# A change to a kernel

A Trainium2 kernel in Tile for eight cores. Each change is traced through the code before it is run; then its result is given, and at the end why.

## The inputs

From the reference program:

~~~python
D_MODEL = 2048
BATCH = 1
SEQ = 1024
DEPTH = 1
MIX_W = D_MODEL
ATT_W = MIX_W // 2
HEAD_DIM = 128
N_ATT_HEADS = ATT_W // HEAD_DIM
CONV_W = MIX_W // 4
CONV_TAPS = 3
POOL_W = MIX_W - ATT_W - CONV_W
POOL_WINDOWS = (2, 4, 8, 16)
POOL_GROUP = POOL_W // len(POOL_WINDOWS)
Q_BLOCK = 128
LN_EPS = 1e-5
DEEPNORM_ALPHA = (2 * DEPTH) ** 0.25
DEEPNORM_BETA = (8 * DEPTH) ** -0.25
IN_WIDTHS = (ATT_W, ATT_W, ATT_W, ATT_W, N_ATT_HEADS,
             CONV_W, CONV_W, CONV_W, CONV_W, POOL_W, POOL_W)
IN_W = sum(IN_WIDTHS)
IN_SPLITS = tuple(sum(IN_WIDTHS[:i + 1]) for i in range(len(IN_WIDTHS) - 1))
kernel_name = "hybrid_fox_shortconv_pool_deepnorm"
_drawn_inputs = setup_float32
def setup_float32(seed: int = 0) -> dict:
    key = jax.random.key(0)
    ks = jax.random.split(key, 10)
    x = jax.random.normal(ks[0], (BATCH, SEQ, D_MODEL), jnp.float32)
    w_in = jax.random.normal(ks[1], (DEPTH, D_MODEL, IN_W), jnp.float32) * D_MODEL ** -0.5
    b_f = jax.random.uniform(ks[2], (DEPTH, N_ATT_HEADS), jnp.float32, 1.0, 4.0)
    conv_w = jax.random.normal(ks[3], (DEPTH, CONV_TAPS, CONV_W), jnp.float32) * CONV_TAPS ** -0.5
    pool_w = jax.random.normal(ks[4], (DEPTH, len(POOL_WINDOWS), POOL_GROUP, POOL_GROUP),
                               jnp.float32) * POOL_GROUP ** -0.5
    pool_scale = 1.0 + 0.1 * jax.random.normal(ks[5], (DEPTH, POOL_W), jnp.float32)
    w_out = jax.random.normal(ks[6], (DEPTH, MIX_W, D_MODEL), jnp.float32) * (
        MIX_W ** -0.5 * DEEPNORM_BETA)
    ln_g = 1.0 + 0.1 * jax.random.normal(ks[7], (DEPTH, D_MODEL), jnp.float32)
    ln_b = 0.02 * jax.random.normal(ks[8], (DEPTH, D_MODEL), jnp.float32)
    return {"x": x, "w_in": w_in, "b_f": b_f, "conv_w": conv_w, "pool_w": pool_w,
            "pool_scale": pool_scale, "w_out": w_out, "ln_g": ln_g, "ln_b": ln_b}
def setup_float32(seed=0):
    import zlib
    import numpy as np
    out = dict(_drawn_inputs(seed))
    spreads = {}
    factors = {'pool_scale': 4.361, 'ln_b': 2.873}
    for name, (base, spread) in spreads.items():
        noise = np.random.default_rng([zlib.crc32(name.encode()), seed]).standard_normal(out[name].shape)
        drawn = base * np.exp(spread * noise) if base else spread * noise
        out[name] = __import__('jax').numpy.asarray(drawn.astype(out[name].dtype))
    for name, factor in factors.items():
        out[name] = (out[name] * factor).astype(out[name].dtype)
    return out
def setup_inputs():
    return {k: jnp.asarray(v).astype(jnp.bfloat16) for k, v in setup_float32(0).items()}
~~~

## The kernel

This version passes the check below. Lines that stand in the diff are not repeated here, as marked.

~~~python
import numpy as np
import ml_dtypes
import concourse.bass as bass
import concourse.tile as tile
from concourse import mybir
BF = mybir.dt.bfloat16
F32 = mybir.dt.float32
ALU = mybir.AluOpType
ACTF = mybir.ActivationFunctionType
ALPHA = 2.0 ** 0.25
SCALE = 128 ** -0.5
NEG = -1.0e30
def input_shard_spec():
    return {}
def _tables():
    bf = ml_dtypes.bfloat16
    idt = np.arange(128)
    ident = np.eye(128, dtype=np.float32)
    upper = (idt[:, None] <= idt[None, :]).astype(np.float32)
    cb = np.concatenate([ident, upper, np.ones((128, 128), np.float32)], 1).astype(bf)
    mask = np.where(idt[None, :] <= idt[:, None], 0.0, NEG).astype(np.float32)
    group = (idt[:, None] % 32 == idt[None, :] % 32).astype(np.float32) * 0.25
    cf = np.concatenate([mask, group], 1).astype(np.float32)
    band = np.zeros((8, 128, 3, 128), np.float32)
    tp = idt[:, None]
    t = idt[None, :]
    for r in range(8):
        w = (2, 4, 8, 16)[r // 2]
        inw = (tp <= t) & (tp > t - w)
        band[r, :, 0] = inw / np.minimum(t + 1, w) - (tp == t)
        band[r, :, 1] = inw / float(w) - (tp == t)
        band[r, :, 2] = ((tp - 128) > t - w) / float(w)
    return cb, cf, band.reshape(8, 128, 384).astype(bf)
def kernel(tc, ins, outs):
    nc = tc.nc
    x, w_in, w_out = ins["x"], ins["w_in"], ins["w_out"]
    out = outs[0]
    cb_np, cf_np, band_np = _tables()
    cb_d = nc.inline_tensor(cb_np, name="cb_tab")
    cf_d = nc.inline_tensor(cf_np, name="cf_tab")
    band_d = nc.inline_tensor(band_np, name="band_tab")
    nc.scalar.preload_act_table_set("natural_log_exp_and_others")
    ps = nc.sync.partition_id()
    pa = nc.scalar.partition_id()
    w3 = w_in[0].rearrange("(k p) n -> p k n", p=128)
    with (
        tc.sbuf_pool(name="over", bufs=1) as ovp,
        tc.tile_pool(name="dr", bufs=1, space=bass.MemoryType.DRAM) as drp,
        tc.sbuf_pool(name="const", bufs=1) as cpool,
# ... lines 50 to 115 stand in the diff
        nat = cpool.tile([128, 8, 192], BF, name="nat")
# ... lines 117 to 195 stand in the diff
                hi = wp.tile([128, 1], BF, name="hi")
                nc.vector.tensor_copy(hi[:], nl[:])
                hif = wp.tile([128, 1], F32, name="hif")
# ... lines 199 to 208 stand in the diff
                if b == 0:
# ... lines 210 to 247 stand in the diff
                tg = wp.tile([128, 256], F32, name="tg", bufs=1)
                silu_div(tg[64:128], ec[64:128], a2[64:128, 0:256])
                o = p * 256
                nc.vector.tensor_mul(uT[64:128, o + 2:o + 258], a2[0:64, 0:256], c1[0:64, :])
                nc.vector.tensor_mul(tg[64:128], tg[64:128], c1[64:128, :])
                yc = wp.tile([128, 256], F32, name="yc", bufs=1)
                nc.vector.tensor_scalar(yc[64:128], uT[64:128, o:o + 256], cwf[64:128, 0:1], None, ALU.mult)
# ... lines 255 to 264 stand in the diff
                    c1 = min(nk, c0 + 512)
                    nc.tensor.matmul(s_ps[:, c0:c1], lhsT=qT[:, b * 128:(b + 1) * 128], rhs=kT[:, c0:c1], start=True, stop=True)
                s_sb = wp.tile([128, 1024], F32, name="ssb")
                mx = wp.tile([128, 2], F32, name="mx")
                if b > 0:
                    nc.vector.tensor_tensor_reduce(s_sb[:, 0:b * 128], s_ps[:, 0:b * 128], ncb[:, 0:b * 128], 1.0, NEG,
                                                   ALU.add, ALU.max, mx[:, 0:1])
                nc.vector.tensor_tensor_reduce(s_sb[:, b * 128:nk], s_ps[:, b * 128:nk], ncds[b][:], 1.0,
                                               mx[:, 0:1] if b > 0 else NEG, ALU.add, ALU.max, mx[:, 1:2])
                nm = wp.tile([128, 1], F32, name="nm")
                nc.vector.tensor_scalar(nm[:], mx[:, 1:2], -1.0, None, ALU.mult)
                pr = wp.tile([128, 1024], BF, name="pr")
                rs = wp.tile([128, 1], F32, name="rs")
                nc.scalar.activation(pr[:, 0:nk], s_sb[:, 0:nk], ACTF.Exp, bias=nm[:], accum_out=rs[:])
                rr = wp.tile([128, 1], F32, name="rr")
# ... lines 280 to 313 stand in the diff
                nc.vector.bn_stats(st[:], zt[:])
# ... lines 315 to 321 stand in the diff
                nc.vector.tensor_add(gs[:, 1:2], gs[:, 1:2], gs[:, 2:3])
                nc.vector.tensor_mul(gs[:, 3:4], gs[:, 0:1], gs[:, 0:1])
                nc.vector.tensor_sub(gs[:, 1:2], gs[:, 1:2], gs[:, 3:4])
                rstd = wp.tile([128, 1], F32, name="rstd")
                nc.scalar.activation(rstd[:], gs[:, 1:2], ACTF.Ln, bias=epst[:])
# ... lines 327 to 349 stand in the diff
~~~

## The check

Each version is built for the chip and then run in the instruction-level simulator with its race detector on. The run must end, and the outputs must be finite and agree with the reference within bounds. A version can fail by a data race, a semaphore race, a deadlock, NaN or inf, wrong values, a read of memory that it has not written, or a refusal by the build. The simulator fills memory that was never written with NaN and refuses most reads of bytes that still belong to an earlier tile. Tile gives a tile its slot at its first write; tiles of one tag take their slots in the order in which the code first writes them, while other ready work may be reordered; a deadlock over slots is found when the kernel is built. The race detector takes semaphore waits and drains, with what follows from them, as order. Queue order serves between TensorE's matmuls and transposes, except in the row-tile case below; on another engine it does not order a compute instruction's write after an earlier compute instruction's read, whatever the distance. It also counts as data races, when nothing orders them, two engines on one PSUM bank and 32-partition quadrant, reads included; two matmuls from different row tiles of one tiling mode into one bank and quadrant; and two Pool instructions in which different Q7 cores both read or both write the same 16 partitions, the cores being counted from each operand's start partition. A wait on an engine's compute instruction covers its earlier compute instructions. Most reads of SBUF or PSUM bytes last written under another tensor's name are refused, padding included.

## Change 1, to the kernel above

~~~diff
--- before.py
+++ after.py
@@ -50,66 +50,65 @@
         tc.sbuf_pool(name="work", bufs=2) as wp,
         tc.psum_pool(name="ps", bufs=1) as pp,
     ):
-        xT = [ovp.tile([128, 8, 16, 32], BF, name=f"xT{p}", offset=p * 8192) for p in range(4)]
-        yr = [cpool.tile([128, 8, 2, 32], BF, name=f"yr{p}") for p in range(4)]
-        og = [drp.tile([256, 2048], BF, name=f"og{p}") for p in range(4)]
+        yrA = [cpool.tile([128, 8, 32], BF, name=f"yrA{p}") for p in range(4)]
+        yrB = [cpool.tile([128, 8, 32], BF, name=f"yrB{p}") for p in range(4)]
+        ysA = [cpool.tile([128, 8, 32], BF, name=f"ysA{p}") for p in range(4)]
+        ysB = [cpool.tile([128, 8, 32], BF, name=f"ysB{p}") for p in range(4)]
+        og = [drp.tile([256, 2048], BF, name=f"og{p}") for p in range(3)]
+        ogs = cpool.tile([128, 8, 512], BF, name="ogs")
         xn = [cpool.tile([128, 16, 256], BF, name=f"xn{p}") for p in range(4)]
-        xsrc = cpool.tile([128, 4, 16, 32], BF, name="xsrc")
-        ysrc = [cpool.tile([128, 8, 2, 32], BF, name=f"ysrc{p}") for p in range(4)]
         osrc = [cpool.tile([128, 512], BF, name=f"osrc{p}") for p in range(4)]
-        xs = cpool.tile([128, 2048], BF, name="xs")
-        for p in range(4):
-            (eng, pid) = ((nc.sync, ps), (nc.scalar, pa))[p % 2]
-            eng.dma_start(out=xs[p * 32:(p + 1) * 32, :], in_=x[0, bass.ds(pid * 32 + p * 256, 32), :])
+        xs = [ovp.tile([128, 2048], BF, name=f"xs{b}", offset=b * 4096) for b in range(8)]
+        wpu = ovp.tile([128, 16, 128], BF, name="wpu", offset=32768)
+        wpuT = ovp.tile([128, 16, 128], BF, name="wpuT", offset=32768 + 4096)
+        wo = [ovp.tile([128, 8, 2048], BF, name="wo0", offset=0), ovp.tile([128, 8, 2048], BF, name="wo1", offset=32768)]
         cb = cpool.tile([128, 384], BF, name="cb")
-        nc.sync.dma_start(out=cb[:], in_=cb_d[:, :])
-        ident, upper, ones = cb[:, 0:128], cb[:, 128:256], cb[:, 256:384]
-        wpu = cpool.tile([128, 16, 128], BF, name="wpu")
+        cf = cpool.tile([128, 256], F32, name="cf")
         wnat = cpool.tile([128, 16, 257], BF, name="wnat")
-        nc.scalar.dma_start(out=wpu[:], in_=w3[:, :, bass.ds((pa // 2) * 128 + 6152, 128)])
-        nc.sync.dma_start(out=wnat[:, :, 0:128], in_=w3[:, :, bass.ds(ps * 128 + 2048, 128)])
-        pw = cpool.tile([128, 64], BF, name="pw")
-        nc.scalar.dma_start(out=pw[:], in_=ins["pool_w"][0, bass.ds(pa // 2, 1), :, bass.ds((pa % 2) * 64, 64)].rearrange("g c d -> (g c) d"))
-        psc = cpool.tile([128, 64], BF, name="psc")
-        nc.scalar.dma_start(out=psc[:], in_=ins["pool_scale"][0:1, bass.ds(pa * 64, 64)].broadcast_to([128, 64]))
-        nc.sync.dma_start(out=wnat[:, :, 192:256], in_=w3[:, :, bass.ds(ps * 64 + 6664, 64)])
-        nc.sync.dma_start(out=wnat[:, :, 256:257], in_=w3[:, :, bass.ds(ps + 4096, 1)])
         wq = cpool.tile([128, 16, 128], BF, name="wq")
         wk = cpool.tile([128, 16, 128], BF, name="wk")
         wg = cpool.tile([128, 16, 128], BF, name="wg")
         wc1 = cpool.tile([128, 16, 128], BF, name="wc1")
         wc2 = cpool.tile([128, 16, 128], BF, name="wc2")
+        pw = cpool.tile([128, 64], BF, name="pw")
+        psc = cpool.tile([128, 64], BF, name="psc")
+        bf_t = cpool.tile([128, 1], BF, name="bf_t")
+        band = cpool.tile([128, 384], BF, name="band")
+        cw = cpool.tile([128, 3], BF, name="cw")
+        xres = cpool.tile([128, 4, 512], BF, name="xres")
+        gb = cpool.tile([128, 2, 512], BF, name="gb")
+        ident, upper, ones = cb[:, 0:128], cb[:, 128:256], cb[:, 256:384]
+        maskt, grp = cf[:, 0:128], cf[:, 128:256]
+        def ldx(eng, b):
+            eng.dma_start(out=xs[b][:], in_=x[0, b * 128:(b + 1) * 128, :])
+        nc.scalar.dma_start(out=cb[:], in_=cb_d[:, :])
+        ldx(nc.sync, 0)
+        ldx(nc.scalar, 1)
+        nc.sync.dma_start(out=wk[:], in_=w3[:, :, bass.ds(ps * 128 + 1024, 128)])
+        ldx(nc.scalar, 2)
+        ldx(nc.sync, 3)
         nc.scalar.dma_start(out=wq[:], in_=w3[:, :, bass.ds(pa * 128, 128)])
-        nc.sync.dma_start(out=wk[:], in_=w3[:, :, bass.ds(ps * 128 + 1024, 128)])
-        bf_t = cpool.tile([128, 1], BF, name="bf_t")
-        nc.scalar.dma_start(out=bf_t[:], in_=ins["b_f"][0:1, bass.ds(pa, 1)].broadcast_to([128, 1]))
-        cf = cpool.tile([128, 256], F32, name="cf")
-        nc.scalar.dma_start(out=cf[:], in_=cf_d[:, :])
-        maskt, grp = cf[:, 0:128], cf[:, 128:256]
-        nc.scalar.dma_start(out=wg[:], in_=w3[:, :, bass.ds(pa * 128 + 3072, 128)])
+        nc.sync.dma_start(out=wpu[:], in_=w3[:, :, bass.ds((ps // 2) * 128 + 6152, 128)])
+        nc.scalar.dma_start(out=pw[:], in_=ins["pool_w"][0, bass.ds(pa // 2, 1), :, bass.ds((pa % 2) * 64, 64)].rearrange("g c d -> (g c) d"))
+        nc.scalar.dma_start(out=psc[:], in_=ins["pool_scale"][0:1, bass.ds(pa * 64, 64)].broadcast_to([128, 64]))
+        nc.sync.dma_start(out=wnat[:, :, 0:128], in_=w3[:, :, bass.ds(ps * 128 + 2048, 128)])
+        nc.sync.dma_start(out=wnat[:, :, 192:256], in_=w3[:, :, bass.ds(ps * 64 + 6664, 64)])
+        nc.sync.dma_start(out=wnat[:, :, 256:257], in_=w3[:, :, bass.ds(ps + 4096, 1)])
+        nc.sync.dma_start(out=bf_t[:], in_=ins["b_f"][0:1, bass.ds(ps, 1)].broadcast_to([128, 1]))
+        nc.sync.dma_start(out=cf[:], in_=cf_d[:, :])
+        nc.sync.dma_start(out=band[:], in_=band_d[bass.ds(ps, 1), :, :].rearrange("r p c -> (r p) c"))
+        nc.sync.dma_start(out=wg[:], in_=w3[:, :, bass.ds(ps * 128 + 3072, 128)])
         nc.sync.dma_start(out=wc1[:, :, 0:64], in_=w3[:, :, bass.ds(ps * 64 + 4616, 64)])
         nc.sync.dma_start(out=wc1[:, :, 64:128], in_=w3[:, :, bass.ds(ps * 64 + 4104, 64)])
+        nc.sync.dma_start(out=cw[64:128, :], in_=ins["conv_w"][0, :, bass.ds(ps * 64, 64)].rearrange("j c -> c j"))
         nc.sync.dma_start(out=wc2[:, :, 0:64], in_=w3[:, :, bass.ds(ps * 64 + 5128, 64)])
         nc.sync.dma_start(out=wc2[:, :, 64:128], in_=w3[:, :, bass.ds(ps * 64 + 5640, 64)])
-        band = cpool.tile([128, 384], BF, name="band")
-        nc.sync.dma_start(out=band[:], in_=band_d[bass.ds(ps, 1), :, :].rearrange("r p c -> (r p) c"))
-        cw = cpool.tile([128, 3], BF, name="cw")
-        nc.sync.dma_start(out=cw[64:128, :], in_=ins["conv_w"][0, :, bass.ds(ps * 64, 64)].rearrange("j c -> c j"))
-        xres = cpool.tile([128, 4, 512], BF, name="xres")
-        xv = x[0].rearrange("(p ri) d -> ri p d", p=4)
-        gb = cpool.tile([128, 2, 512], BF, name="gb")
-        for j in range(4):
-            nc.sync.dma_start(out=xres[j * 32:(j + 1) * 32], in_=xv[bass.ds(ps * 32, 32), :, j * 512:(j + 1) * 512])
-            nc.sync.dma_start(out=gb[j * 32:(j + 1) * 32, 0, :], in_=ins["ln_g"][0:1, j * 512:(j + 1) * 512].broadcast_to([32, 512]))
-            nc.sync.dma_start(out=gb[j * 32:(j + 1) * 32, 1, :], in_=ins["ln_b"][0:1, j * 512:(j + 1) * 512].broadcast_to([32, 512]))
-        wo = [ovp.tile([128, 8, 2048], BF, name="wo0", offset=0), cpool.tile([128, 8, 2048], BF, name="wo1")]
+        for b in range(4, 8):
+            ldx(nc.sync, b)
         wo_att = w_out[0, 0:1024, :].rearrange("(r p) n -> p r n", p=128)
         wo_cv = w_out[0, 1024:1536, :].rearrange("(r p) n -> p r n", p=64)
         wo_pl = w_out[0, 1536:2048, :].rearrange("(r p) n -> p r n", p=64)
-        for q in range(4):
-            sl = slice(q * 2, q * 2 + 2)
-            nc.sync.dma_start(out=wo[1][0:64, sl], in_=wo_pl[:, sl])
-            nc.sync.dma_start(out=wo[1][64:128, sl], in_=wo_cv[:, sl])
+        xv = x[0].rearrange("(p ri) d -> ri p d", p=4)
         qT = cpool.tile([128, 1024], BF, name="qT")
         kT = cpool.tile([128, 1024], BF, name="kT")
         sgT = cpool.tile([128, 1024], BF, name="sgT")
@@ -117,79 +116,71 @@
         ncb = cpool.tile([128, 1024], F32, name="ncb")
         uT = cpool.tile([128, 1026], BF, name="uT")
         nc.vector.memset(uT[64:128, 0:2], 0.0)
-        cwf = cpool.tile([128, 3], F32, name="cwf")
-        nc.vector.tensor_copy(cwf[64:128, :], cw[64:128, :])
-        bfn = cpool.tile([128, 1], F32, name="bfn")
-        nc.vector.tensor_copy(bfn[:], bf_t[:])
         epst = cpool.tile([128, 1], F32, name="epst")
         nc.vector.memset(epst[:], 1e-5)
         onet = cpool.tile([128, 1], F32, name="onet")
         nc.vector.memset(onet[:], 1.0)
+        cwf = cpool.tile([128, 3], F32, name="cwf")
+        bfn = cpool.tile([128, 1], F32, name="bfn")
         with tc.collective(
             replica_groups=[list(range(8))],
-            shared_outs=[t[:] for t in xT + yr + og],
+            shared_outs=[t[:] for t in yrA + yrB + og] + [ogs[:]],
             sems=12,
         ) as cc:
-            def allgather(dst, src, slot):
-                return cc.remote_dma_broadcast_einops(dst, src, remote_sem=cc.sems[slot], repeat="R p c -> S p R c")
-            def alltoall(dst, src, slot):
-                return cc.remote_dma_broadcast_einops(dst, src, remote_sem=cc.sems[slot], rearrange="R p S c -> S p R c")
-            for h in range(2):
-                pt = pp.tile([128, 8, 128], BF, name=f"xtp{h}", tag="pp", bufs=2)
-                for k in range(8):
-                    nc.tensor.transpose(pt[:, k, :], xs[:, (h * 8 + k) * 128:(h * 8 + k + 1) * 128], ident)
-                dst = xsrc[:, :, h * 8:(h + 1) * 8, :].rearrange("c p k i -> c k p i")
-                src = pt[:].rearrange("c k (p i) -> c k p i", p=4)
-                if h == 0:
-                    nc.vector.tensor_copy(dst, src)
-                else:
-                    nc.scalar.copy(dst, src)
-            for p in range(4):
-                inc = allgather(xT[p][:].rearrange("c r k i -> c r (k i)"), xsrc[:, p].rearrange("c k i -> c (k i)"), p)
-                cc.wait_inc(cc.sems[p], inc, acquire=[xT[p][:]])
-            def relayout(p):
+            def tr(b):
+                p, hb = b // 2, b % 2
                 for h in range(2):
-                    ks = slice(h * 8, h * 8 + 8)
-                    nc.vector.tensor_copy(xn[p][:, ks, :].rearrange("c k (r i) -> c k r i", r=8),
-                                          xT[p][:, :, ks, :].rearrange("c r k i -> c k r i"))
-            pws = cpool.tile([128, 64], BF, name="pws")
-            nc.vector.tensor_mul(pws[:], pw[:], psc[:])
-            wpuT = cpool.tile([128, 16, 128], BF, name="wpuT")
-            for h in range(2):
-                pt = pp.tile([128, 8, 128], BF, name=f"wpt{h}", tag="pp", bufs=2)
-                for k in range(8):
-                    nc.tensor.transpose(pt[:, k, :], wpu[:, h * 8 + k, :], ident)
-                if h == 0:
-                    nc.vector.tensor_copy(wpuT[:, 0:8], pt[:])
-                else:
-                    nc.scalar.copy(wpuT[:, 8:16], pt[:])
-            for h in range(2):
-                pw_ps = pp.tile([128, 8, 64], F32, name=f"pwps{h}", tag="pp", bufs=2)
-                for k in range(8):
-                    nc.tensor.matmul(pw_ps[:, k, :], lhsT=wpuT[:, h * 8 + k, :], rhs=pws[:], start=True, stop=True)
-                nc.vector.tensor_copy(wnat[:, h * 8:(h + 1) * 8, 128:192], pw_ps[:])
+                    pt = pp.tile([128, 8, 128], BF, name=f"xtp{b}_{h}", tag="pp", bufs=3)
+                    for k in range(8):
+                        nc.tensor.transpose(pt[:, k, :], xs[b][:, (h * 8 + k) * 128:(h * 8 + k + 1) * 128], ident)
+                    dst = xn[p][:, h * 8:(h + 1) * 8, hb * 128:(hb + 1) * 128]
+                    if h == 0:
+                        nc.vector.tensor_copy(dst, pt[:])
+                    else:
+                        nc.scalar.copy(dst, pt[:])
+            def fold():
+                pws = cpool.tile([128, 64], BF, name="pws")
+                nc.vector.tensor_mul(pws[:], pw[:], psc[:])
+                for h in range(2):
+                    pt = pp.tile([128, 8, 128], BF, name=f"wpt{h}", tag="pp", bufs=3)
+                    for k in range(8):
+                        nc.tensor.transpose(pt[:, k, :], wpu[:, h * 8 + k, :], ident)
+                    if h == 0:
+                        nc.vector.tensor_copy(wpuT[:, 0:8], pt[:])
+                    else:
+                        nc.scalar.copy(wpuT[:, 8:16], pt[:])
+                for h in range(2):
+                    pw_ps = pp.tile([128, 8, 64], F32, name=f"pwps{h}", tag="pp", bufs=3)
+                    for k in range(8):
+                        nc.tensor.matmul(pw_ps[:, k, :], lhsT=wpuT[:, h * 8 + k, :], rhs=pws[:], start=True, stop=True)
+                    if h == 0:
+                        nc.vector.tensor_copy(wnat[:, h * 8:(h + 1) * 8, 128:192], pw_ps[:])
+                    else:
+                        nc.scalar.copy(wnat[:, h * 8:(h + 1) * 8, 128:192], pw_ps[:])
+                nc.vector.tensor_copy(bfn[:], bf_t[:])
             def silu_div(dst, e, g):
                 nc.vector.tensor_scalar(e, e, 1.0, None, ALU.add)
                 nc.vector.reciprocal(e, e)
                 nc.vector.tensor_mul(dst, g, e)
-            ncds = {}
-            def nat_proj(b):
+            ncds, sgps, uhs, yps = {}, {}, {}, {}
+            def nat_mm(b):
                 p, hb = b // 2, b % 2
-                acc = pp.tile([128, 512], F32, name=f"nat{b}", tag="pp", bufs=2)
+                acc = pp.tile([128, 512], F32, name=f"nat{b}", tag="pp", bufs=3)
                 for k in range(16):
                     nc.tensor.matmul(acc[:, 0:257], lhsT=xn[p][:, k, hb * 128:hb * 128 + 128], rhs=wnat[:, k, :],
                                      start=(k == 0), stop=(k == 15))
-                nc.scalar.copy(nat[:, b, :], acc[:, 0:192])
-                eg = wp.tile([128, 64], F32, name="eg")
-                nc.scalar.activation(eg[:], acc[:, 192:256], ACTF.Exp, scale=-1.0)
-                sgp = wp.tile([128, 64], F32, name="sgp")
-                silu_div(sgp[:], eg[:], acc[:, 192:256])
                 z = wp.tile([128, 1], F32, name="z")
                 nc.vector.tensor_add(z[:], acc[:, 256:257], bfn[:])
                 za = wp.tile([128, 1], F32, name="za")
                 nc.vector.scalar_tensor_tensor(za[:], z[:], -1.0, z[:], ALU.mult, ALU.min)
                 nc.scalar.activation(za[:], za[:], ACTF.Exp)
                 nc.scalar.activation(za[:], za[:], ACTF.Ln, bias=onet[:])
+                eg = wp.tile([128, 64], F32, name="eg")
+                nc.scalar.activation(eg[:], acc[:, 192:256], ACTF.Exp, scale=-1.0)
+                nc.scalar.copy(nat[:, b, :], acc[:, 0:192])
+                sgp = wp.tile([128, 64], F32, name="sgp", bufs=3)
+                silu_div(sgp[:], eg[:], acc[:, 192:256])
+                sgps[b] = sgp
                 nl = wp.tile([128, 1], F32, name="nl")
                 nc.vector.tensor_scalar(nl[:], z[:], -1.0, 0.0, ALU.mult, ALU.max)
                 nc.vector.tensor_add(nl[:], nl[:], za[:])
@@ -199,10 +190,13 @@
                 nc.vector.tensor_copy(hif[:], hi[:])
                 lo = wp.tile([128, 1], F32, name="lo")
                 nc.vector.tensor_sub(lo[:], nl[:], hif[:])
-                uh = wp.tile([128, 2, 128], BF, name="uh")
+                uh = wp.tile([128, 2, 128], BF, name="uh", bufs=3)
                 nc.vector.tensor_scalar(uh[:, 0], upper, hif[:], None, ALU.mult)
                 nc.vector.tensor_scalar(uh[:, 1], upper, lo[:], None, ALU.mult)
-                cps = pp.tile([128, 512], F32, name=f"cps{b}", tag="sm", bufs=1)
+                uhs[b] = uh
+            def nat_p0(b):
+                uh = uhs[b]
+                cps = pp.tile([128, 512], F32, name=f"cps{b}", tag="sm", bufs=2)
                 nc.tensor.matmul(cps[:, 0:128], lhsT=ones, rhs=uh[:, 0], start=True, stop=False)
                 nc.tensor.matmul(cps[:, 0:128], lhsT=ones, rhs=uh[:, 1], start=False, stop=True)
                 sl = slice(b * 128, (b + 1) * 128)
@@ -210,38 +204,48 @@
                     nc.vector.tensor_copy(ncb[:, sl], cps[:, 0:128])
                 else:
                     nc.vector.tensor_scalar(ncb[:, sl], cps[:, 0:128], ncb[:, b * 128 - 1:b * 128], None, ALU.add)
-                ncd = wp.tile([128, 128], F32, name="ncd")
+                ncd = wp.tile([128, 128], F32, name="ncd", bufs=4)
                 nc.vector.tensor_add(ncd[:], ncb[:, sl], maskt)
                 ncds[b] = ncd
-                zp = pp.tile([128, 512], F32, name=f"zp{b}", tag="sm", bufs=1)
+                zp = pp.tile([128, 512], F32, name=f"zp{b}", tag="sm", bufs=2)
                 bd = band[:, 0:128] if b == 0 else band[:, 128:256]
                 nc.tensor.matmul(zp[:, 0:64], lhsT=bd, rhs=nat[:, b, 128:192], start=True, stop=(b == 0))
                 if b > 0:
                     nc.tensor.matmul(zp[:, 0:64], lhsT=band[:, 256:384], rhs=nat[:, b - 1, 128:192], start=False, stop=True)
-                yp = wp.tile([128, 64], BF, name="yp")
-                nc.vector.tensor_mul(yp[:], zp[:, 0:64], sgp[:])
-                ypt = pp.tile([128, 1024], BF, name=f"ypt{b}", tag="sm", bufs=1)
-                nc.tensor.transpose(ypt[0:64, 0:128], yp[:], ident)
-                nc.vector.tensor_copy(ysrc[p][0:64, hb * 4:hb * 4 + 4, 1, :], ypt[0:64, 0:128].rearrange("c (s i) -> c s i", s=4))
+                yp = wp.tile([128, 64], BF, name="yp", bufs=3)
+                nc.vector.tensor_mul(yp[:], zp[:, 0:64], sgps[b][:])
+                yps[b] = yp
+            def nat_p1(b):
+                p, hb = b // 2, b % 2
+                ypt = pp.tile([128, 1024], BF, name=f"ypt{b}", tag="sm", bufs=2)
+                nc.tensor.transpose(ypt[0:64, 0:128], yps[b][:], ident)
+                nc.scalar.copy(ysB[p][0:64, hb * 4:hb * 4 + 4, :], ypt[0:64, 0:128].rearrange("c (s i) -> c s i", s=4))
             def tproj(p, w, name):
-                acc = pp.tile([128, 512], F32, name=f"{name}{p}", tag="pp", bufs=2)
+                acc = pp.tile([128, 512], F32, name=f"{name}{p}", tag="pp", bufs=3)
                 for k in range(16):
                     nc.tensor.matmul(acc[:, 0:256], lhsT=w[:, k, :], rhs=xn[p][:, k, :], start=(k == 0), stop=(k == 15))
                 return acc
-            def proj_qk(p):
-                sl = slice(p * 256, (p + 1) * 256)
+            def pk(p):
                 acc = tproj(p, wk, "k")
-                nc.scalar.copy(kT[:, sl], acc[:, 0:256])
+                nc.scalar.copy(kT[:, p * 256:(p + 1) * 256], acc[:, 0:256])
+            def pq(p):
                 acc = tproj(p, wq, "q")
-                nc.scalar.mul(qT[:, sl], acc[:, 0:256], SCALE)
+                nc.scalar.mul(qT[:, p * 256:(p + 1) * 256], acc[:, 0:256], SCALE)
+            def pg(p):
                 acc = tproj(p, wg, "g")
                 e = wp.tile([128, 256], F32, name="ega")
                 nc.scalar.activation(e[:], acc[:, 0:256], ACTF.Exp, scale=-1.0)
-                silu_div(sgT[:, sl], e[:], acc[:, 0:256])
-            def proj_rest(p):
+                silu_div(sgT[:, p * 256:(p + 1) * 256], e[:], acc[:, 0:256])
+            c1s = {}
+            def pc1(p):
                 a1 = tproj(p, wc1, "c1")
-                c1 = wp.tile([128, 256], F32, name="c1s", bufs=1)
+                c1 = wp.tile([128, 256], F32, name="c1s", bufs=2)
                 nc.scalar.copy(c1[:], a1[:, 0:256])
+                if p == 0:
+                    nc.vector.tensor_copy(cwf[64:128, :], cw[64:128, :])
+                c1s[p] = c1
+            def pc2(p):
+                c1 = c1s[p]
                 a2 = tproj(p, wc2, "c2")
                 ec = wp.tile([128, 256], F32, name="ec", bufs=1)
                 nc.scalar.activation(ec[64:128], a2[64:128, 0:256], ACTF.Exp, scale=-1.0)
@@ -255,10 +259,10 @@
                 for j in (1, 2):
                     nc.vector.scalar_tensor_tensor(yc[64:128], uT[64:128, o + j:o + j + 256], cwf[64:128, j:j + 1], yc[64:128],
                                                    ALU.mult, ALU.add)
-                nc.vector.tensor_mul(ysrc[p][64:128, :, 1, :], yc[64:128].rearrange("c (s i) -> c s i", s=8),
+                nc.vector.tensor_mul(ysB[p][64:128, :, :], yc[64:128].rearrange("c (s i) -> c s i", s=8),
                                      tg[64:128].rearrange("c (s i) -> c s i", s=8))
-            def attn(b):
-                p, hb = b // 2, b % 2
+            prs, dgs, pTs = {}, {}, {}
+            def a1(b):
                 nk = (b + 1) * 128
                 s_ps = pp.tile([128, 1024], F32, name=f"s{b}", tag="s", bufs=1)
                 for c0 in range(0, nk, 512):
@@ -280,34 +284,50 @@
                 nc.vector.reciprocal(rr[:], rs[:])
                 dg = wp.tile([128, 128], BF, name="dg")
                 nc.vector.tensor_scalar(dg[:], ident, rr[:], None, ALU.mult)
+                prs[b], dgs[b] = pr, dg
+            def a2(b):
+                pr, dg = prs[b], dgs[b]
                 pT = wp.tile([128, 8, 128], BF, name="pT")
                 for g0 in range(0, b + 1, 4):
                     g1 = min(b + 1, g0 + 4)
-                    t_ps = pp.tile([128, 4, 128], F32, name=f"pt{b}_{g0}", tag="pt", bufs=2)
+                    t_ps = pp.tile([128, 4, 128], F32, name=f"pt{b}_{g0}", tag="pt", bufs=1)
                     for j in range(g0, g1):
                         nc.tensor.matmul(t_ps[:, j - g0, :], lhsT=pr[:, j * 128:(j + 1) * 128], rhs=dg[:], start=True, stop=True)
                     if g0 == 0:
                         nc.vector.tensor_copy(pT[:, g0:g1], t_ps[:, 0:g1 - g0])
                     else:
                         nc.scalar.copy(pT[:, g0:g1], t_ps[:, 0:g1 - g0])
-                yv = pp.tile([128, 512], F32, name=f"yv{b}", tag="sm", bufs=1)
+                pTs[b] = pT
+            def a3(b):
+                p, hb = b // 2, b % 2
+                pT = pTs[b]
+                yv = pp.tile([128, 512], F32, name=f"yv{b}", tag="sm", bufs=2)
                 for j in range(b + 1):
                     nc.tensor.matmul(yv[:, 0:128], lhsT=nat[:, j, 0:128], rhs=pT[:, j, :], start=(j == 0), stop=(j == b))
-                nc.vector.tensor_mul(ysrc[p][:, hb * 4:hb * 4 + 4, 0, :], yv[:, 0:128].rearrange("c (s i) -> c s i", s=4),
+                nc.vector.tensor_mul(ysA[p][:, hb * 4:hb * 4 + 4, :], yv[:, 0:128].rearrange("c (s i) -> c s i", s=4),
                                      sgT[:, b * 128:(b + 1) * 128].rearrange("c (s i) -> c s i", s=4))
-            def send_y(p):
-                inc = alltoall(yr[p][:].rearrange("c r a i -> c r (a i)"), ysrc[p][:].rearrange("c s a i -> c s (a i)"), 4 + p)
-                cc.wait_inc(cc.sems[4 + p], inc, acquire=[yr[p][:]])
-            def out_proj(p):
-                acc = pp.tile([128, 512], F32, name=f"op{p}", tag="op", bufs=1)
-                n = 0
-                for a in (1, 0):
-                    for r in range(8):
-                        for j in range(4):
-                            nc.tensor.matmul(acc[j * 32:(j + 1) * 32, :], lhsT=yr[p][:, r, a, :],
-                                             rhs=wo[a][:, r, j * 512:(j + 1) * 512],
-                                             start=(n == 0), stop=(n == 15), tile_position=(0, j * 32))
-                        n += 1
+            incs = {}
+            def send(dst, src, slot):
+                incs[slot] = cc.remote_dma_broadcast_einops(dst[:], src[:], remote_sem=cc.sems[slot], rearrange="R p S c -> S p R c")
+            def sB(p):
+                send(yrB[p], ysB[p], 4 + p)
+            def sA(p):
+                send(yrA[p], ysA[p], p)
+            accs = {}
+            def opm(p, a):
+                yr = (yrA, yrB)[a][p]
+                slot = a * 4 + p
+                cc.wait_inc(cc.sems[slot], incs[slot], acquire=[yr[:]])
+                if a == 1:
+                    accs[p] = pp.tile([128, 512], F32, name=f"op{p}", tag="pp", bufs=3)
+                acc = accs[p]
+                for r in range(8):
+                    for j in range(4):
+                        nc.tensor.matmul(acc[j * 32:(j + 1) * 32, :], lhsT=yr[:, r, :],
+                                         rhs=wo[a][:, r, j * 512:(j + 1) * 512],
+                                         start=(a == 1 and r == 0), stop=(a == 0 and r == 7), tile_position=(0, j * 32))
+            def ln(p):
+                acc = accs[p]
                 zt = wp.tile([128, 512], F32, name="zt")
                 nc.vector.scalar_tensor_tensor(zt[:], xres[:, p, :], ALPHA, acc[:], ALU.mult, ALU.add)
                 st = wp.tile([128, 6], F32, name="st")
@@ -315,7 +335,7 @@
                 mv = wp.tile([128, 3], F32, name="mv")
                 nc.vector.bn_aggr(mv[:, 0:2], st[:])
                 nc.vector.tensor_mul(mv[:, 2:3], mv[:, 0:1], mv[:, 0:1])
-                gp = pp.tile([128, 512], F32, name=f"gp{p}", tag="sm", bufs=1)
+                gp = pp.tile([128, 512], F32, name=f"gp{p}", tag="sm", bufs=2)
                 nc.tensor.matmul(gp[:, 0:3], lhsT=grp, rhs=mv[:], start=True, stop=True)
                 gs = wp.tile([128, 4], F32, name="gs")
                 nc.vector.tensor_copy(gs[:, 0:3], gp[:, 0:3])
@@ -327,23 +347,56 @@
                 nc.scalar.activation(rstd[:], rstd[:], ACTF.Exp, scale=-0.5)
                 nc.vector.scalar_tensor_tensor(zt[:], zt[:], gs[:, 0:1], gb[:, 0, :], ALU.subtract, ALU.mult)
                 nc.vector.scalar_tensor_tensor(osrc[p][:], zt[:], rstd[:], gb[:, 1, :], ALU.mult, ALU.add)
-                inc = cc.remote_dma_broadcast_einops(og[p][:], osrc[p][:], remote_sem=cc.sems[8 + p],
-                                                     repeat="R (j i) c -> S (R i) (j c)", sizes=dict(j=4))
-                cc.wait_inc(cc.sems[8 + p], inc, acquire=[og[p][:]])
-                nc.sync.dma_start(out=out[0, p * 256:(p + 1) * 256, :], in_=og[p][:])
-            for p in range(4):
-                relayout(p)
-            for q in range(4):
-                sl = slice(q * 2, q * 2 + 2)
-                nc.sync.dma_start(out=wo[0][:, sl], in_=wo_att[:, sl])
-            for p in range(4):
-                nat_proj(2 * p)
-                nat_proj(2 * p + 1)
-                proj_qk(p)
-                attn(2 * p)
-                attn(2 * p + 1)
-                proj_rest(p)
-                send_y(p)
-                if p > 0:
-                    out_proj(p - 1)
-            out_proj(3)
+                if p < 3:
+                    incs[8 + p] = cc.remote_dma_broadcast_einops(og[p][:], osrc[p][:], remote_sem=cc.sems[8 + p],
+                                                         repeat="R (j i) c -> S (R i) (j c)", sizes=dict(j=4))
+                else:
+                    incs[8 + p] = cc.remote_dma_broadcast_einops(ogs[:], osrc[p][:], remote_sem=cc.sems[8 + p],
+                                                         repeat="R p c -> S p R c")
+            def store(p):
+                dst = og[p][:] if p < 3 else ogs[:]
+                cc.wait_inc(cc.sems[8 + p], incs[8 + p], acquire=[dst])
+                if p < 3:
+                    nc.sync.dma_start(out=out[0, p * 256:(p + 1) * 256, :], in_=dst)
+                else:
+                    for j in range(4):
+                        (nc.sync, nc.scalar)[j % 2].dma_start(
+                            out=out[0, p * 256:(p + 1) * 256, j * 512:(j + 1) * 512].rearrange("(r i) c -> i r c", i=32),
+                            in_=ogs[j * 32:(j + 1) * 32])
+            def late_loads():
+                for q in range(4):
+                    sl = slice(q * 2, q * 2 + 2)
+                    nc.sync.dma_start(out=wo[1][0:64, sl], in_=wo_pl[:, sl])
+                    nc.sync.dma_start(out=wo[1][64:128, sl], in_=wo_cv[:, sl])
+                for q in range(4):
+                    sl = slice(q * 2, q * 2 + 2)
+                    nc.sync.dma_start(out=wo[0][:, sl], in_=wo_att[:, sl])
+                for j in range(4):
+                    nc.sync.dma_start(out=xres[j * 32:(j + 1) * 32], in_=xv[bass.ds(ps * 32, 32), :, j * 512:(j + 1) * 512])
+                    nc.sync.dma_start(out=gb[j * 32:(j + 1) * 32, 0, :], in_=ins["ln_g"][0:1, j * 512:(j + 1) * 512].broadcast_to([32, 512]))
+                    nc.sync.dma_start(out=gb[j * 32:(j + 1) * 32, 1, :], in_=ins["ln_b"][0:1, j * 512:(j + 1) * 512].broadcast_to([32, 512]))
+            tr(0); tr(1); pk(0); tr(2); tr(3); pk(1); pq(0); pq(1)
+            fold()
+            nat_mm(0); nat_mm(1); nat_p0(0); nat_mm(2); nat_p0(1); nat_p1(0); nat_mm(3)
+            pg(0); a1(0); nat_p0(2); nat_p1(1)
+            pg(1); a2(0); a1(1); nat_p0(3); nat_p1(2)
+            pc1(0); a3(0); a2(1); a1(2); nat_p1(3)
+            pc2(0); a3(1); sB(0); sA(0); a2(2); a1(3)
+            tr(4); tr(5)
+            pc1(1); a3(2); a2(3)
+            tr(6); tr(7)
+            late_loads()
+            pc2(1); a3(3); sB(1); sA(1)
+            pk(2); pq(2); nat_mm(4); nat_mm(5); nat_p0(4); pg(2); a1(4); nat_p0(5); nat_p1(4)
+            pc1(2); a2(4); a1(5); nat_p1(5)
+            pc2(2); a3(4); a2(5)
+            opm(0, 1); a3(5); sB(2); sA(2); opm(0, 0); ln(0)
+            pk(3); pq(3); nat_mm(6); nat_mm(7); nat_p0(6); pg(3); a1(6); nat_p0(7); nat_p1(6)
+            store(0)
+            pc1(3); a2(6); a1(7); nat_p1(7)
+            pc2(3); a3(6); sB(3)
+            opm(1, 1); a2(7)
+            opm(1, 0); a3(7); sA(3); ln(1)
+            opm(2, 1); opm(2, 0); ln(2)
+            opm(3, 1); opm(3, 0); ln(3)
+            store(1); store(2); store(3)
~~~

### Trace

1. Hunks in diff order.
 - Tiles: `xT`, `yr`, `xsrc`, `ysrc` go. `yrA/yrB/ysA/ysB` (four of `[128, 8, 32]` each) and `ogs` enter `cpool`; eight `xs{b}`, and `wpu`, `wpuT`, `wo1` enter `ovp` at offsets.
 - Loads: each core reads all of x; queues are reassigned; `wo`, `xres`, `gb` move into `late_loads`.
 - Collective: `shared_outs` changes; twelve semaphores stay.
 - `tr` replaces gather and relayout; `fold` holds the pool fold.
 - `nat_proj` splits into `nat_mm`, `nat_p0`, `nat_p1`; the projections into `pk`, `pq`, `pg`, `pc1`, `pc2`; attention into `a1`, `a2`, `a3`.
 - PSUM: `pp` 3, `sm` 2, `pt` 1, `s` 1; tag `op` goes.
 - `send`, `opm`, `ln`, `store` and a new schedule at the end.

2. SBUF space in bytes. `cpool`: yr/ys 8192, `ogs` 8192, `xn` 32768, `osrc` 4096, `cb` 768, `cf` 1024, `wnat` 8224, five weights 20480, `pw`/`psc` 256, `band` 768, `xres` and `gb` 6144, `qT/kT/sgT` 6144, `nat` 3072, `ncb` 4096, `uT` 2080, the small ones and `pws` about 320: 106624. `ovp` reaches 65536. The work tiles in sight come to about 33920. The sum is 206080 against about 212,800. The earlier version's tiles sum to about 211456, so the footprint shrinks. Space closes.

3. PSUM. `pp` tiles are 2 KiB (`[128, 8, 128]` BF, `[128, 512]` F32): 3 banks. `sm` takes 2, `s` of 1024 F32 takes 2, `pt` takes 1. That is 8 of the 8 banks the Trainium skill's PSUM page gives.

4. Layout of `xn`. `tr(b)` transposes `xs[b][:, (h*8+k)*128 ...]` into `pt[:, k, :]` and copies it to `xn[p][:, h*8:(h+1)*8, hb*128:(hb+1)*128]`. For b=0 tokens 0..127 land in columns 0..127 of `xn[0]`; b=3 gives p=1, columns 128..255; b=7 gives p=3, columns 128..255. The old relayout put token r*32+i of block p at column r*32+i, the same order. Eight bf16 transposes fill one bank with even, aligned runs. The copies run on VectorE and ScalarE, both able to read PSUM.

5. Overlays. `wo0` covers 0..32767, exactly `xs0..xs7`; `wo1` covers 32768..65535, over `wpu` and `wpuT`. Can `wo` be written before the old readers finish? `late_loads()` follows `tr(7)` and `fold()`, and all xs loads are issued at the top, so a `wo0` write must await the xs releases. `wo0` is fully rewritten by four slices of two r; `wo1` by both partition halves in each slice. No stale name is read.

6. A sharper question: `wo1` has no data dependency, so could it take its slot after `wpu` is released but before `wpuT` is first written? Then `wpuT` would wait on `wo1`, whose readers depend on `fold`: a cycle. `wpuT[:, 0:8]` is written by VectorE from `wpt0`, needing only the h=0 transposes; `wpu` is released only after the eight h=1 transposes. Before fold, TensorE has `pk(1); pq(0); pq(1)`, whose drains `nc.scalar.copy` and `nc.scalar.mul` are on ScalarE, so VectorE is free for that copy. The copy also comes earlier in the code than the h=1 transposes. The window needs the copy to be scheduled behind them; unlikely, but not excluded by the printed lines.

7. `fold` and first writes. `pws` is made before its matmuls. `wnat` columns 0:128, 192:256 and 256:257 come by DMA, 128:192 from `pw_ps`, before `nat_mm(0)`. `bfn` is written in `fold`, read by `nat_mm`; `cwf` is written in `pc1(0)`, read by `pc2(0)`. `wpu` uses `(ps // 2)` on sync, `pw` uses `pa` on scalar; each register matches its engine.

8. Rotation over delayed readers. `sgp`, `uh`, `yp` have 3 slots: order mm0, mm1, p0(0), mm2, p0(1), p1(0), mm3. At mm2 only b=1 is still pending, and `yp2` is written after p1(0) in the code. `ncd` has 4: p0(0), p0(1), a1(0), p0(2), a1(1), p0(3); at most two or three live. `pr`, `dg`, `pT` have 2: a1(0), a2(0), a1(1), a3(0), a2(1), a1(2), a3(1), a2(2); each reader precedes the next reuse. Later, a1(5) comes after a2(4) and a2(7) after a3(6)'s code. `c1s` has 2, with pc1 followed by its pc2. No slot cycle.

9. Values against order. `a1(b)` needs `kT`, `qT`, `ncb` and `ncds[b]`: a1(2) follows p0(2) and pk/pq(1); a1(4) follows pk(2), pq(2), p0(4); a1(7) follows p0(7). In p0 the cumulative column `b*128-1` comes from the previous p0, called in order 0..7. `a3(b)` needs `sgT`: pg(0) before a3(0), pg(1) before a3(2), pg(2) before a3(4), pg(3) before a3(6). The local names `a1`, `a2` in `pc1`/`pc2` shadow the functions only inside those bodies.

10. Are sends complete? `sB(0)` follows p1(0), p1(1) (partitions 0..63) and pc2(0) (64..127). `sA(0)` follows a3(0), a3(1). `sB(2)` follows p1(4), p1(5), pc2(2); `sA(2)` follows a3(5). `sB(3)` follows p1(7) and pc2(3); `sA(3)` follows a3(7). The pattern `R p S c -> S p R c` matches `[128, 8, 32]` at both ends.

11. Semaphores. `sA` uses slots 0..3, `sB` 4..7, the output sends 8..11. `opm(p, a)` waits on `a*4+p`: a=1 gives 4+p for B, a=0 gives p for A. Each semaphore carries one transfer and one wait, so no other increment can satisfy a wait. Every wait follows its send in the common program, as opm(0,1) follows sB(0) and opm(3,0) follows sA(3). No core waits for something a peer sends only afterwards.

12. Output accumulation. `opm(p,1)` begins with `start` at r=0 for each of four column tiles; `opm(p,0)` continues and stops at r=7. Each j writes its own 32-partition quadrant, so by the PSUM page a clear touches only that quadrant's bank, and column tiles may share a bank. Between the halves run a3(5) in `sm`, a2(7) in `pt` and a3(7) in `sm`: other banks. The held `pp` slot blocks nothing, since no other `pp` tile is first written before `ln(p)`, and two slots would remain.

13. Final store. `osrc[3]` partition j*32+i holds token r*32+i, columns j*512 on. `ogs` receives it at `[p, R, c]`. The store reads `ogs[j*32:(j+1)*32]` as (i, r, c) into `(r i) c -> i r c`, 32x8x512 on both sides. `store` acquires `og[p]` or `ogs` first; rows 0..767 and 768..1023 cover the output. `xres` and `gb` are loaded long before `ln(0)`.

14. Weighing. No certain fault appears. The riskiest new access is `wo1` over `wpu`/`wpuT`; it is held by `late_loads()` following `fold()`, and `wpuT`'s first write needs only the h=0 transposes, well before `wpu` is released. If anything failed, a build-time slot cycle there would be met first. The forecast is a pass.

Verdict before the run: it passes the check (chance of passing: 76 in 100).

### Result

The version passed the check.

## Why change 1 passed

A near version read memory that it had not written, or went out of bounds:

~~~text
concourse.bass_interp.WorkerFailure: Worker process crashed during simulation: 1 (exit code 1), 2 (exit code 1), 3 (exit code 1), 4 (exit code 1), 5 (exit code 1), 6 (exit code 1), 7 (exit code 1), 8 (exit code 1)
Worker 1 raised RuntimeError: Attempt to read data for sbuf tensor cwf_205 (id: 66) accessed memory that's uninitialized
(The other workers' errors are in this exception's `raised`, and on stderr.)
~~~

From that version to this one:

~~~diff
--- before.py
+++ after.py
@@ -242,4 +242,6 @@
                 c1 = wp.tile([128, 256], F32, name="c1s", bufs=2)
                 nc.scalar.copy(c1[:], a1[:, 0:256])
+                if p == 0:
+                    nc.vector.tensor_copy(cwf[64:128, :], cw[64:128, :])
                 c1s[p] = c1
             def pc2(p):
@@ -363,5 +365,4 @@
                             in_=ogs[j * 32:(j + 1) * 32])
             def late_loads():
-                nc.vector.tensor_copy(cwf[64:128, :], cw[64:128, :])
                 for q in range(4):
                     sl = slice(q * 2, q * 2 + 2)
~~~

The easiest place to break was the order of first write and first read of `cwf`. The change takes the convert away from the preamble and puts it under `if p == 0:` in `pc1`. The first reader is `pc2(0)`, where `tensor_scalar` takes `cwf[64:128, 0:1]` and the next two instructions take `cwf[64:128, j:j + 1]`. In the printed schedule `pc1(0)` stands one line above `pc2(0)`, so the write is traced first, and Tile orders the reads after it. `cw[64:128, :]` is loaded earlier still.

The near version had the same `nc.vector.tensor_copy(cwf[64:128, :], cw[64:128, :])` in `late_loads`, which is called after `pc2(0)`. Its run stopped with `cwf_205` "accessed memory that's uninitialized". The message names the tensor, not the reading instruction; that reader is likely the `tensor_scalar` of `pc2(0)`.

The deciding rule comes from the code and the message: a dependency reaches only a write traced before the read, and the simulator refuses most reads of unwritten bytes. Before the change the convert stood ahead of the collective and protected every reader.

`wait_inc`, as called here, executes nothing and holds no engine: this core's later reads and writes of the buffers in `acquire=` wait for the count.

On a chip. No chip run of this version is shown, and a pass in the simulator leaves that open.

The trace in hindsight. Step 7 decided it: `cwf` is written in `pc1(0)` and read by `pc2(0)`.

Step 2 is false: "The work tiles in sight come to about 33920". With 32-byte padding the printed work tiles sum to 34304, giving 206464 rather than 206080; the earlier version comes to 211712, not "about 211456". All lie under about 212,800, so the space still closes. Step 12 is wrong in one place: `a3(7)` does not run between the halves, since the schedule has `opm(1, 0); a3(7)`, after the accumulation has ended and before `ln(1)`; it still uses another bank, so the conclusion stands.

The passing build settles step 6's doubt about a slot cycle between `wo1` and `wpuT` for this schedule; step 6 rested partly on a guess about reordering. Step 14 ranked that overlay as the riskiest access, whereas the near run broke on `cwf`.

To carry over. When one-time setup is moved into a helper that is called later, find in the schedule the first call that reads the result, and check that the call which writes it comes before.
